# A change to a kernel

A Trainium2 kernel in Tile for eight cores. Each change is traced through the code before it is run; then its result is given, and at the end why.

## The inputs

From the reference program:

~~~python
D_MODEL = 2048
BATCH = 1
SEQ = 256
DEPTH = 1
CHUNK = 64
Q_BLOCK = 128
MIX_WIDTH = D_MODEL
ATTN_WIDTH = MIX_WIDTH // 2
RET_WIDTH = MIX_WIDTH - ATTN_WIDTH
ATTN_HEADS = 8
HEAD_DIM = ATTN_WIDTH // ATTN_HEADS
KV_HEADS = 2
KV_WIDTH = KV_HEADS * HEAD_DIM
IDX_HEADS = 16
IDX_DIM = 64
TOPK_MAX = 256
RET_HEADS = 8
RET_DK = RET_WIDTH // RET_HEADS
RET_DV = RET_WIDTH // RET_HEADS
ROT_BASE = 10000.0
N_GROUPS = 4
EXPERTS_PER_GROUP = 8
N_EXPERTS = N_GROUPS * EXPERTS_PER_GROUP
TOP_EXPERTS = 2
EXPERT_FF = D_MODEL // 4
EPS = 1e-6
IN_SPLITS = (ATTN_WIDTH, KV_WIDTH, KV_WIDTH,
             IDX_HEADS * IDX_DIM, IDX_DIM, IDX_HEADS,
             RET_WIDTH, RET_WIDTH, RET_WIDTH, RET_WIDTH)
IN_WIDTH = sum(IN_SPLITS)
kernel_name = "hybrid_dsa_retention_hmoe"
_drawn_inputs = setup_float32
def setup_float32(seed: int = 0) -> dict:
    key = jax.random.key(0)
    ks = jax.random.split(key, 16)
    f32 = jnp.float32
    def nrm(k, shape, fan_in):
        return jax.random.normal(k, shape, f32) * (fan_in ** -0.5)
    def gain(k, shape):
        return 1.0 + 0.01 * jax.random.normal(k, shape, f32)
    return {
        "x": jax.random.normal(ks[0], (BATCH, SEQ, D_MODEL), f32),
        "norm1_g": gain(ks[1], (DEPTH, D_MODEL)),
        "w_in": nrm(ks[2], (DEPTH, D_MODEL, IN_WIDTH), D_MODEL),
        "q_norm_g": gain(ks[3], (DEPTH, HEAD_DIM)),
        "k_norm_g": gain(ks[4], (DEPTH, HEAD_DIM)),
        "idx_k_ln_w": gain(ks[5], (DEPTH, IDX_DIM)),
        "idx_k_ln_b": 0.01 * jax.random.normal(ks[6], (DEPTH, IDX_DIM), f32),
        "ret_norm_g": gain(ks[7], (DEPTH, RET_WIDTH)),
        "w_out": nrm(ks[8], (DEPTH, MIX_WIDTH, D_MODEL), MIX_WIDTH),
        "norm2_g": gain(ks[9], (DEPTH, D_MODEL)),
        "w_group": nrm(ks[10], (DEPTH, D_MODEL, N_GROUPS), D_MODEL),
        "w_router": nrm(ks[11], (DEPTH, N_GROUPS, D_MODEL, EXPERTS_PER_GROUP), D_MODEL),
        "w1": nrm(ks[12], (DEPTH, N_EXPERTS, D_MODEL, EXPERT_FF), D_MODEL),
        "w3": nrm(ks[13], (DEPTH, N_EXPERTS, D_MODEL, EXPERT_FF), D_MODEL),
        "w2": nrm(ks[14], (DEPTH, N_EXPERTS, EXPERT_FF, D_MODEL), EXPERT_FF),
    }
def setup_float32(seed=0):
    import zlib
    import numpy as np
    out = dict(_drawn_inputs(seed))
    spreads = {}
    factors = {'q_norm_g': 5.297,
     'k_norm_g': 6.074,
     'idx_k_ln_b': 4.309,
     'ret_norm_g': 4.447,
     'norm2_g': 3.047}
    for name, (base, spread) in spreads.items():
        noise = np.random.default_rng([zlib.crc32(name.encode()), seed]).standard_normal(out[name].shape)
        drawn = base * np.exp(spread * noise) if base else spread * noise
        out[name] = __import__('jax').numpy.asarray(drawn.astype(out[name].dtype))
    for name, factor in factors.items():
        out[name] = (out[name] * factor).astype(out[name].dtype)
    return out
def setup_inputs():
    return {k: jnp.asarray(v).astype(jnp.bfloat16) for k, v in setup_float32(0).items()}
~~~

## The kernel

This version passes the check below. Parts that the changes do not touch are left out, as marked.

~~~python
import ml_dtypes
import numpy as np
import concourse.bass as bass
from concourse import mybir
from concourse.replica_groups import get_cc_xor_peer_info
F32 = mybir.dt.float32
BF16 = mybir.dt.bfloat16
A = mybir.AluOpType
AF = mybir.ActivationFunctionType
AX = mybir.AxisListType
BF16_NP = ml_dtypes.bfloat16
GROUPS = [list(range(8))]
EPS = 1e-6
NEG = -1.0e30
DEPTH = 4
CAP = 32
def input_shard_spec():
    return {}
def _tables():
    half = 64
    inv = (1.0 / (np.float32(10000.0) ** np.linspace(0.0, 1.0, half, dtype=np.float32))).astype(np.float32)
    ang = (np.arange(256, dtype=np.float32)[:, None] * inv[None, :]).astype(np.float32)
    c, s = np.cos(ang.astype(np.float64)), np.sin(ang.astype(np.float64))
    rot = np.stack([c, s]).reshape(2, 2, 128, 64).transpose(2, 0, 1, 3).reshape(128, 256).astype(np.float32)
    lg = np.log1p(-np.exp2(-5.0 - np.arange(8)))
    core = []
    for r in range(8):
        half_of = np.zeros((128, 2), np.float32)
        half_of[:, r // 4] = 1.0
        vis = np.where(np.arange(4) <= r // 2, 0.0, NEG)
        vis = np.broadcast_to(vis, (128, 4))
        n = np.arange(256).reshape(2, 128).T
        gq = np.exp(lg[r] * n)
        gk = np.exp(-lg[r] * n) * 128.0 ** -0.5
        core.append(np.concatenate([half_of, vis, gq, gk], 1).astype(np.float32))
    return rot, np.stack(core)
C_ID, C_ONE, C_CAU, C_G4, C_IO, C_F32, C_UP, C_SS, C_SH = 0, 128, 256, 384, 512, 544, 544, 672, 736
K_SEL, K_VIS, K_GQ, K_GK, K_N = 0, 2, 6, 8, 10
def kernel(tc, ins, outs):
    nc = tc.nc
    V, S, PE, G = nc.vector, nc.scalar, nc.tensor, nc.gpsimd
    rot_np, core_np = _tables()
    rot_d = nc.inline_tensor(rot_np, "tab_rot")
    core_d = nc.inline_tensor(core_np, "tab_core")
    pid = nc.partition_id()
    x_d = ins["x"][0]
    win = ins["w_in"][0]
    wout_d = ins["w_out"][0]
    with tc.sbuf_pool(name="sb", bufs=1) as sb, tc.psum_pool(name="pp", bufs=6) as pp, tc.psum_pool(name="pq", bufs=1) as pq:
        def T(name, shape, dt, off):
            return sb.tile(shape, dt, name=name, offset=off)
        def PS(shape, dt=F32, own=None):
            if own is None:
                full = pp.tile([128, 512], F32, name="bank", tag="bank")
            else:
                full = pq.tile([128, 512], F32, name=own, tag=own)
            n = int(np.prod(shape[1:]))
            if dt == F32:
                ap = full[0:shape[0], 0:n]
            else:
                ap = full[:].bitcast(dt)[0:shape[0], 0:n]
            if len(shape) == 3:
                ap = ap.rearrange("p (a b) -> p a b", a=shape[1])
            elif len(shape) == 4:
                ap = ap.rearrange("p (a b c) -> p a b c", a=shape[1], b=shape[2])
            return ap
        WB = 16384
        W0 = 65152
        wt = []
        for e in range(4):
            where = [W0 + (3 * e + i) * WB for i in range(3)] if e < 3 else [None, W0, None]
            wt.append([T(f"w{i}_{e}", [128, 16, 512] if i < 2 else [128, 4, 2048], BF16, where[i]) if where[i] is not None else None for i in range(3)])
        w2c = T("w2c", [128, 8, 4, 256], BF16, W0 + WB)
        split = [T("w0_3a", [128, 8, 512], BF16, 9216), T("w0_3b", [128, 8, 512], BF16, 30720)]
        def wcols(e, i, a, b):
            if e == 3 and i == 0:
                return split[a // 8][:, a % 8:a % 8 + b - a, :]
            return wt[e][i][:, a:b, :]
        E2 = W0 + 2 * 3 * WB
        xth = T("xth", [128, 16, 256], BF16, E2)
        xtl = T("xtl", [128, 16, 256], BF16, E2 + 8192)
        wr = T("wr", [128, 16, 512], BF16, E2 + 16384)
        o = E2 + 2 * WB
        qi = T("qi", [128, 8, 64], F32, o)
        tqs = T("tqs", [128, 256], F32, o + 2048)
        kT = T("kT", [128, 2, 256], F32, o + 3072)
        kTs = T("kTs", [128, 512], F32, o + 5120)
        ikn = T("ikn", [128, 2, 128], F32, o + 7168)
        ikT = T("ikT", [128, 256], F32, o + 8192)
        rd = T("rd", [128, 4, 256], F32, o + 9216)
        sc = T("sc", [128, 256], F32, o + 13312)
        mb = T("mb", [128, 256], F32, o + 14336)
        m8 = T("m8", [128, 8], F32, o + 15360)
        cstb = T("cstb", [128, C_SH], BF16, 0)
        cst = T("cst", [128, C_F32], F32, 1472)
        csn = T("csn", [128, 256], F32, 3648)
        cor = T("cor", [128, K_N], F32, 5696)
        vecT = T("vecT", [128, 32], F32, 5984)
        wrt = T("wrt", [128, 2, 36], F32, 6112)
        st = T("st", [128, 64], F32, 6400)
        st2 = T("st2", [128, 64], F32, 6656)
        g2b = T("g2b", [128, 256], F32, 6912)
        vrw2 = T("vrw2", [8, 128], BF16, 8896)
        vrow = T("vrow", [32, 128], BF16, 7936)
        wrb = T("wrb", [128, 4, 2, 8], BF16, 8192)
        wgb = T("wgb", [128, 2, 4], BF16, 8320)
        g2r = T("g2r", [1, 256], BF16, 8352)
        g2p = T("g2p", [128, 2], BF16, 9152)
        wsel = T("wsel", [128, 4], F32, 8864)
        xt = T("xt", [128, 2, 2048], BF16, 9216)
        wk = T("wk", [128, 16, 80], BF16, 17408)
# ... lines 112 to 129 left out
        with nc.allow_low_precision("bf16 hi/lo pairs and expert activations"):
            V.memset(warm[:], 0.0)
            V.memset(cstb[:], 1.0)
            ident = cst[:, C_ID:C_ID + 128]
            ones = cst[:, C_ONE:C_ONE + 128]
            identb = cstb[:, C_ID:C_ID + 128]
            oneb, upb = cstb[:, C_ONE:C_ONE + 128], cstb[:, C_UP:C_UP + 128]
            ssb = cstb[:, C_SS:C_SS + 64]
            cau, g4 = cst[:, C_CAU:C_CAU + 128], cst[:, C_G4:C_G4 + 128]
            iota1 = cst[:, C_IO:C_IO + 32]
            G.affine_select(identb, oneb, [[1, 128]], A.is_equal, 0.0, base=0, channel_multiplier=-1)
            G.affine_select(upb, oneb, [[1, 128]], A.is_gt, 0.0, base=0, channel_multiplier=-1)
            G.affine_select(cau, oneb, [[1, 128]], A.is_ge, 0.0, base=0, channel_multiplier=-1)
            G.iota(iota1, [[1, 32]], base=1, channel_multiplier=0, allow_small_or_imprecise_dtypes=True)
            G.memset(ones, 1.0)
            G.tensor_copy(ident, identb)
            G.tensor_tensor(ssb, identb[:, 0:64], identb[:, 64:128], A.add)
            G.tensor_tensor(g4[:, 0:64], ident[:, 0:64], ident[:, 64:128], A.add)
            G.tensor_tensor(g4[:, 0:32], g4[:, 0:32], g4[:, 32:64], A.add)
            for i in range(1, 4):
                G.tensor_copy(g4[:, 32 * i:32 * i + 32], g4[:, 0:32])
            wps_ = PS([128, 512])
            for _ in range(12):
                PE.matmul(wps_, warm[:, 0:128], warm[:], start=True, stop=True)
            nc.sync.dma_start(out=xt[:, 0, :], in_=x_d[0:128, :])
            nc.sync.dma_start(out=vrow[0:16, :], in_=ins["norm1_g"][0].rearrange("(a b) -> a b", b=128))
            nc.sync.dma_start(out=xt[:, 1, :], in_=x_d[128:256, :])
            def load_cols(w, start, n):
                nc.sync.dma_start(out=w[:], in_=win[:, bass.ds(start, n)].rearrange("(j p) f -> p j f", p=128))
            stream = []
            small = [
                (cor[:], core_d[bass.ds(pid, 1), :, :].rearrange("o p f -> p (o f)")),
                (vrw2[2:3, :].rearrange("p (r d) -> p r d", r=2), ins["idx_k_ln_w"][:, :].unsqueeze(1).broadcast_to([1, 2, 64])),
                (vrw2[3:4, :].rearrange("p (r d) -> p r d", r=2), ins["idx_k_ln_b"][:, :].unsqueeze(1).broadcast_to([1, 2, 64])),
                (vrw2[0:1, :], ins["q_norm_g"][:, :]),
                (vrw2[1:2, :], ins["k_norm_g"][:, :]),
                (vrw2[4:5, :], ins["ret_norm_g"][:, bass.ds(pid * 128, 128)]),
                (csn[:], rot_d[:, :]),
                (g2p[:], ins["norm2_g"][0, bass.ds(pid * 256, 256)].rearrange("(p a) -> p a", a=2)),
                (g2r[:], ins["norm2_g"][:, bass.ds(pid * 256, 256)]),
                (wgb[:], ins["w_group"][0, bass.ds(pid * 256, 256), :].rearrange("(p a) g -> p a g", a=2)),
                (wrb[:], ins["w_router"][0, :, bass.ds(pid * 256, 256), :].rearrange("g (p a) e -> p g a e", a=2)),
            ]
            def load_small():
                if small:
                    out, in_ = small.pop(0)
                    nc.sync.dma_start(out=out, in_=in_)
            def put(out, in_):
                d = nc.sync.dma_start(out=out, in_=in_)
                if len(stream) >= DEPTH:
                    tc.add_manual_dep(d.ins, stream[-DEPTH].ins.name, mybir.DependencyInfo(mybir.DependencyClass.Sync, mybir.DependencyReason.DATA))
                stream.append(d)
                load_small()
# ... lines 183 to 188 left out
            for c in range(4):
                for h in range(2):
                    put(wr[:, 4 * c:4 * c + 4, 256 * h:256 * h + 256], win[512 * c:512 * c + 512, bass.ds((pid // 2) * 256 + (pid % 2) * 2048 + 2640 + 1024 * h, 256)].rearrange("(j p) f -> p j f", p=128))
            def load_expert(e, which=(0, 1, 2)):
                for i in which:
                    load_part(e, i)
            def load_part(e, i, chunks=range(8)):
                src = ins[("w1", "w3", "w2")[i]][0, bass.ds(pid * 4 + e, 1), :, :].rearrange("o (j p) f -> p (o j) f", p=128)
                for c in chunks:
                    if i < 2:
                        put(wcols(e, i, 2 * c, 2 * c + 2), src[:, 2 * c:2 * c + 2, :])
                    else:
                        n, f = c // 2, 2 * (c % 2)
                        put(wt[e][i][:, f:f + 2, 512 * n:512 * n + 512], src[:, f:f + 2, 512 * n:512 * n + 512])
            def load_w2c():
                for r in range(4):
                    put(w2c[:, r], ins["w2"][0, 4 * r + 3, :, bass.ds(pid * 256, 256)].rearrange("(j p) f -> p j f", p=128))
                last = ins["w2"][0, 16:32, :, bass.ds(pid * 256, 256)].rearrange("(r e) f c -> e f r c", e=4)
                for f in range(4):
                    put(w2c[:, 4:8, f, :], last[3, 128 * f:128 * f + 128])
            def keep_warm(n):
                fill = PS([128, 512])
                for _ in range(n):
                    PE.matmul(fill, cstb[:, 0:128], cstb[:, 128:640], start=True, stop=True)
            junk = T("junk", [128, 2048], BF16, 30720)
            S.preload_act_table_set("natural_log_exp_and_others")
            eps_t = st[:, 63:64]
            V.memset(eps_t, EPS)
            def rsqrt(out, in_, scale, refine=None):
                S.activation(out, in_, AF.Ln, bias=eps_t, scale=scale)
                S.activation(out, out, AF.Exp, scale=-0.5)
            def sigmoid(out, in_):
                S.activation(out, in_, AF.Exp, scale=-1.0)
                V.tensor_scalar(out, out, 1.0, 1.0e18, A.add, A.min)
                S.activation(out, out, AF.Ln)
                S.activation(out, out, AF.Exp, scale=-1.0)
            def late(i, anchor=None):
                tc.add_manual_dep(i.ins, (anchor or last_x).ins.name, mybir.DependencyInfo(mybir.DependencyClass.NoSync, mybir.DependencyReason.DATA))
            vps = PS([128, 16], BF16)
            PE.transpose(vps, vrow[0:16, :], identb[0:16, 0:16])
            V.tensor_copy(vecT[:, 0:16], vps)
            g1T, qg, kg, lnw, lnb, rg_ = vecT[:, 0:16], vecT[:, 16:17], vecT[:, 17:18], vecT[:, 18:19], vecT[:, 19:20], vecT[:, 20:21]
            S.activation(junk[:], xt[:, 0, :], AF.Square, accum_out=st[:, 0:1])
            for k in range(16):
                tp = PS([128, 256], BF16)
                for t in range(2):
                    PE.transpose(tp[:, 128 * t:128 * t + 128], xt[:, t, 128 * k:128 * k + 128], identb)
                last_h = S.activation(xth[:, k, :], tp, AF.Copy, scale=g1T[:, k:k + 1])
                last_x = V.scalar_tensor_tensor(xtl[:, k, :], tp, g1T[:, k:k + 1], xth[:, k, :], A.mult, A.subtract)
            late(S.activation(junk[:], xt[:, 1, :], AF.Square, accum_out=st[:, 1:2]), last_h)
            rsqrt(st[:, 2:4], st[:, 0:2], 1.0 / 2048)
            V.tensor_scalar(st[:, 4:6], st[:, 0:2], EPS / 2048, EPS * EPS, A.mult, A.add)
            rstd1 = [st[:, 2:3], st[:, 3:4]]
            def project(w, n, evac):
                ps = [PS([128, n]) for _ in range(2)]
                for k in range(16):
                    for t in range(2):
                        for h, xx in enumerate((xth, xtl)):
                            PE.matmul(ps[t], xx[:, k, 128 * t:128 * t + 128], w[:, k, :], start=(k == 0 and h == 0), stop=(k == 15 and h == 1))
                for t in range(2):
                    evac(t, ps[t])
            def ag(dst, src, pat):
                with tc.collective(replica_groups=GROUPS, alternate_barrier_sems=True, shared_outs=[dst], sems=1) as cc:
                    (sem,) = cc.sems
                    inc = cc.remote_dma_broadcast_einops(dst, src, remote_sem=sem, repeat=pat)
                    cc.wait_inc(sem, inc, acquire=[dst])
            def a2a(dst, src, pat):
                with tc.collective(replica_groups=GROUPS, alternate_barrier_sems=True, shared_outs=[dst], sems=1) as cc:
                    (sem,) = cc.sems
                    inc = cc.remote_dma_broadcast_einops(dst, src, remote_sem=sem, rearrange=pat)
                    cc.wait_inc(sem, inc, acquire=[dst])
            load_expert(0)
            def evacK(t, ps):
                S.activation(pjK[:, t, :], ps, AF.Copy, scale=rstd1[t])
            mid_engines = {mybir.EngineType.PE, mybir.EngineType.DVE, mybir.EngineType.Activation}
            def project_qi(b):
                ps = PS([128, 256])
                for k in range(16):
                    for h, xx in enumerate((xth, xtl)):
                        PE.matmul(ps, wqi[:, k, 128 * b:128 * b + 128], xx[:, k, :], start=(k == 0 and h == 0), stop=(k == 15 and h == 1))
                V.tensor_copy(qis[:, :, b, :], ps.rearrange("p (s q) -> p s q", s=8))
            project(wk, 80, evacK)
# ... lines 271 to 275 left out
            for c in range(4):
                put(wo[:, 4 * c:4 * c + 4, :], wo_src[:, 4 * c:4 * c + 4, :])
            load_expert(1)
            csq = T("csq", [128, 2, 2, 2, 64], F32, 13312)
            sel = T("sel", [128, 2, 32], F32, 51264)
            rep = T("rep", [128, 2, 4, 32], F32, o + 2048)
            rps = [PS([128, 512], own=f"rp{t}") for t in range(2)]
            ret_left = [(k, t, h) for t in range(2) for k in range(16) for h in range(2)]
            def ret_mm(n):
                for _ in range(min(n, len(ret_left))):
                    k, t, h = ret_left.pop(0)
                    PE.matmul(rps[t], (xth, xtl)[h][:, k, 128 * t:128 * t + 128], wr[:, k, :], start=(k == 0 and h == 0), stop=(k == 15 and h == 1), skip_group_check=True)
            bst = st2[:, 0:12].rearrange("p (t s) -> p t s", t=2)
            mv = st2[:, 12:16].rearrange("p (t s) -> p t s", t=2)
            vis = cor[:, K_VIS:K_VIS + 4]
            with tc.manual_schedule(engines=mid_engines):
                vps2 = PS([128, 5], BF16)
                PE.transpose(vps2, vrw2[0:5, :], identb[0:5, 0:5])
                V.tensor_copy(vecT[:, 16:21], vps2)
                for t in range(2):
                    V.tensor_scalar(sel[:, t, :], ident[:, bass.ds((pid % 4) * 32, 32)], cor[:, K_SEL + t:K_SEL + t + 1], None, A.mult)
                    V.tensor_copy(rep[:, t], sel[:, t].unsqueeze(1).broadcast_to([128, 4, 32]))
                    V.tensor_scalar(sele[:, t, :], sel[:, t, :], st[:, 4 + t:5 + t], None, A.mult)
                ret_mm(6)
                wps = PS([128, 16])
                for t in range(2):
                    PE.matmul(wps, rep[:, t].rearrange("p a b -> p (a b)"), recvK[:, t, 624:640], start=(t == 0), stop=(t == 1))
                for t in range(2):
                    V.bn_stats(bst[:, t], recvK[:, t, 560:624])
                    V.bn_aggr(mv[:, t], bst[:, t])
                rsqrt(st2[:, 16:18], mv[:, :, 1], 1.0)
                V.tensor_scalar(st2[:, 28:30], mv[:, :, 1], EPS, None, A.add)
                for p4 in range(4):
                    src = wps[32 * p4:32 * p4 + 32, :].rearrange("p (h q o) -> p q o h", h=2, q=4, o=2)[:, p4]
                    V.tensor_scalar(wsel[32 * p4:32 * p4 + 32, :].rearrange("p (o h) -> p o h", o=2), src, 1.0 / 32.0, None, A.mult)
                V.tensor_tensor(st2[:, 30:32], st2[:, 16:18], st2[:, 16:18], A.mult)
                V.tensor_tensor(st2[:, 30:32], st2[:, 30:32], st2[:, 28:30], A.mult)
                V.tensor_scalar(st2[:, 30:32], st2[:, 30:32], -0.5, 1.5, A.mult, A.add)
                V.tensor_tensor(st2[:, 16:18], st2[:, 16:18], st2[:, 30:32], A.mult)
                S.copy(kvc[:].rearrange("p t (r c) -> p t r c", r=7), recvK[:].rearrange("p t (r c) -> p t r c", r=8)[:, :, 0:7, 0:74])
                eps_ = PS([128, 32])
                for t in range(2):
                    PE.matmul(eps_, ones, sele[:, t, :], start=(t == 0), stop=(t == 1))
                ret_mm(6)
                kps = PS([128, 256])
                for t in range(2):
                    for d in range(2):
                        V.tensor_scalar(ikn[:, t, 64 * d:64 * d + 64], recvK[:, t, 560:624], mv[:, t, 0:1], st2[:, 16 + t:17 + t], A.subtract, A.mult)
                    PE.transpose(kps[:, 128 * t:128 * t + 128], ikn[:, t, :], ident)
                V.tensor_scalar(ikT[:], kps, lnw, lnb, A.mult, A.add)
                V.tensor_copy(eB[:], eps_)
                ktp = PS([128, 2, 256])
# ... lines 328 to 336 left out
                S.activation(ktsf, ktpf, AF.Square)
                S.copy(ktf, ktpf)
                for od in range(2):
                    for hf in range(2):
# ... lines 341 to 343 left out
                nk = PS([128, 512])
                PE.matmul(nk, ones, ktsf, start=True, stop=True)
                sps = PS([128, 256])
                for i in range(4):
# ... lines 348 to 352 left out
                nq = PS([128, 256])
                PE.matmul(nq, ones, tqsf, start=True, stop=True)
                V.tensor_tensor(sc[:].rearrange("p (c k) -> p c k", c=4), sps.rearrange("p (c k) -> p c k", c=4), vis.unsqueeze(2).broadcast_to([128, 4, 64]), A.add)
                for r in range(8):
                    V.max(m8[:], sc[:])
                    V.match_replace(sc[:], m8[:], sc[:], -3.0e38)
                V.tensor_scalar(mb[:], sc[:], -2.0e38, NEG, A.is_gt, A.mult)
                V.scalar_tensor_tensor(tqsf.rearrange("p (a b) -> p a b", a=8), nq.rearrange("p (a b) -> p a b", a=8), 1.0 / 128, eB[:].unsqueeze(1).broadcast_to([128, 8, 32]), A.mult, A.add)
                S.activation(tqsf, tqsf, AF.Ln)
                S.activation(tqsf, tqsf, AF.Exp, scale=-0.5)
# ... lines 363 to 369 left out
                def evac_ret(t):
                    src = rps[t].rearrange("p (k h f) -> p k h f", k=2, h=2)
                    V.tensor_scalar(rsrc[:, t, :, :], src[:, :, bass.ds((pid + 1) % 2, 1), :].rearrange("p k o f -> p k (o f)"), rstd1[t], None, A.mult)
                    S.activation(rbuf[:, 0, t, :, :], src[:, :, bass.ds(pid % 2, 1), :].rearrange("p k o f -> p k (o f)"), AF.Copy, scale=rstd1[t])
                evac_ret(0)
                sm = T("sm", [128, 2, 256], F32, o + 5120)
                V.scalar_tensor_tensor(sm[:], sp, 128.0 ** -0.5, mb[:].unsqueeze(1).broadcast_to([128, 2, 256]), A.mult, A.add)
                V.tensor_reduce(st2[:, 20:22], sm[:], AX.X, A.max, negate=True)
                pr = T("pr", [128, 2, 256], F32, o + 9216)
                for g in range(2):
                    S.activation(pr[:, g, :], sm[:, g, :], AF.Exp, bias=st2[:, 20 + g:21 + g], accum_out=st2[:, 22 + g:23 + g])
                V.reciprocal(st2[:, 24:26], st2[:, 22:24])
                for g in range(2):
                    V.tensor_scalar(pr[:, g, :], pr[:, g, :], st2[:, 24 + g:25 + g], None, A.mult)
                for i in range(2):
                    for t in range(2):
                        V.tensor_scalar(csq[:, i, :, t, :], csn[:].rearrange("p (c t d) -> p c t d", c=2, t=2)[:, :, t, :], cor[:, K_GQ + 2 * i + t:K_GQ + 2 * i + t + 1], None, A.mult)
                evac_ret(1)
                ptp = PS([128, 2, 2, 128])
                for kt in range(2):
                    for g in range(2):
                        PE.transpose(ptp[:, kt, g, :], pr[:, g, 128 * kt:128 * kt + 128], ident)
                pT = T("pT", [128, 2, 2, 128], F32, o + 11264)
                S.copy(pT[:], ptp)
                ops = PS([128, 2, 128])
                for g in range(2):
                    for kt in range(2):
                        PE.matmul(ops[:, g, :], kvc[:, kt, 256 + 128 * g:384 + 128 * g], pT[:, kt, g, :], start=(kt == 0), stop=(kt == 1))
                opf = ops.rearrange("p a b -> p (a b)")
                S.copy(sA[:, 0, :], opf)
                V.tensor_tensor(sA[:, 1, :], opf, sA[:, 0, :], A.subtract)
            theirs = rbuf[:, 1].rearrange("p t k f -> p (t k f)")
            with tc.collective(replica_groups=GROUPS, alternate_barrier_sems=True, shared_outs=[theirs], sems=1) as cc:
# ... lines 403 to 416 left out
            with tc.manual_schedule(engines=mid_engines):
                def mine(ti):
                    return rbuf[:, bass.ds((pid + ti // 2) % 2, 1), :, ti % 2, :].rearrange("p o t c -> p (o t) c")
                rth = T("rth", [128, 2, 128], F32, 27648 + 512)
                S.activation(rth[:], mine(3), AF.Exp, scale=-1.0)
                rqk = T("rqk", [128, 2, 256], F32, 32768)
                rot = [[a.rearrange("p t (h d) -> p t h d", h=2) for a in (mine(i), ro1[:, i], ro2[:, i])] for i in range(2)]
                for i, (rv, r1, r2) in enumerate(rot):
                    V.tensor_tensor(r1, rv, csq[:, i, 0].unsqueeze(2).broadcast_to([128, 2, 2, 64]), A.mult)
                    V.tensor_tensor(r2, rv, csq[:, i, 1].unsqueeze(2).broadcast_to([128, 2, 2, 64]), A.mult)
                S.copy(rr[:, 0], mine(2))
                for i, (rv, r1, r2) in enumerate(rot):
                    for h in range(2):
                        V.tensor_tensor(r1[:, :, h, :], r1[:, :, h, :], r2[:, :, 1 - h, :], A.subtract if h == 0 else A.add)
                    rtp = PS([128, 256])
                    for t in range(2):
                        PE.transpose(rtp[:, 128 * t:128 * t + 128], ro1[:, i, t, :], ident)
                    S.copy(rqk[:, i, :], rtp)
                V.tensor_scalar(rth[:], rth[:], 1.0, 1.0e18, A.add, A.min)
                S.activation(rth[:], rth[:], AF.Ln)
                S.activation(rth[:], rth[:], AF.Exp, scale=-1.0)
# ... lines 438 to 442 left out
                V.tensor_tensor(inn[:, 0:128], inp[0][:, 0:128], cau, A.mult)
                S.copy(inn[:, 128:256], inp[0][:, 128:256])
                V.tensor_tensor(inn[:, 256:384], inp[1], cau, A.mult)
                gps = PS([128, 256])
                PE.matmul(gps, cstb[0:1, C_ONE:C_ONE + 128], g2r[:], start=True, stop=True)
                V.tensor_tensor(wrt[:, :, 0:4], wgb[:], g2p[:].unsqueeze(2).broadcast_to([128, 2, 4]), A.mult)
                V.tensor_tensor(wrt[:, :, 4:36].rearrange("p a (g e) -> p a g e", g=4), wrb[:].rearrange("p g a e -> p a g e"), g2p[:].unsqueeze(2).unsqueeze(2).broadcast_to([128, 2, 4, 8]), A.mult)
                V.tensor_copy(g2b[:], gps)
                rop = PS([128, 2, 128])
                PE.matmul(rop[:, 0, :], inn[:, 0:128], rr[:, 0, 0, :], start=True, stop=True)
                PE.matmul(rop[:, 1, :], inn[:, 128:256], rr[:, 0, 0, :], start=True, stop=False)
                PE.matmul(rop[:, 1, :], inn[:, 256:384], rr[:, 0, 1, :], start=False, stop=True)
                rsq = T("rsq", [128, 2, 128], F32, 36864)
# ... lines 456 to 485 left out
            with tc.manual_schedule(engines=mid_engines):
                left = [(t, r, l) for t in range(2) for r in range(8) for l in range(2)]
                def out_mm(n):
                    for _ in range(n):
                        t, r, l = left.pop(0)
                        PE.matmul(mps[t], rD[:, r, l, 128 * t:128 * t + 128], wo[:, 8 + r, :], start=False, stop=(r == 7 and l == 1), skip_group_check=True)
                xtp = [PS([128, 2, 128]) for _ in range(2)]
                lps = PS([128, 2, 36])
                def gain(t):
                    V.tensor_tensor(x2[:, t, :], mps[t], xsl[:, t, :], A.add)
                    S.activation(junk2[:], x2[:, t, :], AF.Square, accum_out=Lp[:, t, 36:37])
                def turn(t):
                    for d in range(2):
                        PE.transpose(xtp[t][:, d, :], x2[:, t, :].rearrange("p (c a) -> p a c", a=2)[:, d, :], ident)
                    S.copy(xg2T[:, t, :], xtp[t].rearrange("p d c -> p (d c)"))
                def logits(t):
                    for d in range(2):
                        PE.matmul(lps[:, t, :], xg2T[:, t, 128 * d:128 * d + 128], wrt[:, d, :], start=(d == 0), stop=(d == 1))
# ... lines 504 to 590 left out
            def s1_mm(e):
                pa = PS([128, 512])
                for k in range(8):
                    for kh in range(2):
                        for w in range(2):
                            j = 2 * kh + w
                            PE.matmul(pa[32 * j:32 * j + 32, :], XgT[:, 8 * kh + k, 32 * e:32 * e + 32], wcols(e, w, 8 * kh + k, 8 * kh + k + 1)[:, 0, :], start=(k == 0), stop=(k == 7), tile_position=(0, 32 * j))
                S.copy(ab[e % 2][:], pa)
            def s1_act(e):
                i = e % 2
                pt = PS([128, 4, 64])
                for f in range(4):
                    PE.matmul(pt[:, f, :], ab[i][:, 128 * f:128 * f + 128], ssb, start=True, stop=True)
                V.tensor_copy(tb[i][:], pt[:, :, 32:64])
                sigmoid(th[i][:], pt[:, :, 0:32])
                V.tensor_tensor(tb[i][:], tb[i][:], pt[:, :, 0:32], A.mult)
                V.tensor_tensor(mid[e][:], th[i][:], tb[i][:], A.mult)
            def stage2(Y, ns):
                for n in ns:
                    py = PS([96, 512])
                    for f in range(4):
                        for e in range(3):
                            PE.matmul(py[32 * e:32 * e + 32, :], mid[e][:, f, :], wt[e][2][:, f, 512 * n:512 * n + 512], start=(f == 0), stop=(f == 3), tile_position=(0, 32 * e))
                    if n % 2:
                        S.copy(Y[:, 512 * n:512 * n + 512], py)
                    else:
                        V.tensor_copy(Y[:, 512 * n:512 * n + 512], py)
            CG = T("CG", [128, 2, 32, 32], BF16, 47104)
            for t in range(2):
                V.tensor_tensor(CG[:, t], posm[:, t, :].unsqueeze(2).broadcast_to([128, 32, 32]), iota1.unsqueeze(1).broadcast_to([128, 32, 32]), A.is_equal)
                G.tensor_tensor(CG[:, t], CG[:, t], comb[:, t, :].unsqueeze(2).broadcast_to([128, 32, 32]), A.mult)
            CG3 = T("CG3", [128, 2, 8, 32], BF16, 51712)
            for t in range(2):
                G.tensor_copy(CG3[:, t], CG[:, t].rearrange("p (r e) s -> p r e s", r=8)[:, :, 3, :])
            B = W0 + 3 * WB
# ... lines 626 to 632 left out
            with tc.manual_schedule(engines=mid_engines):
                s1_mm(2)
                s1_act(1)
            recvM = T("recvM", [128, 8, 4, 32], BF16, B + 8192)
            Yc = T("Yc", [128, 2, 256], BF16, B + 12288)
            CT3 = T("CT3", [128, 2, 256], BF16, B + 14336)
            recvY = T("recvY", [96, 8, 256], BF16, B + 20480)
            CT = T("CT", [96, 8, 256], BF16, 21504)
            def transposed(dst, n, src):
                for h in range(4):
                    cp = PS([n, 2, 256], BF16)
                    for r in range(2):
                        for t in range(2):
                            PE.transpose(cp[:, r, 128 * t:128 * t + 128], src(2 * h + r, t), identb)
                    S.copy(dst[:, 2 * h:2 * h + 2, :], cp)
            with tc.manual_schedule(engines=mid_engines):
                s1_act(2)
                transposed(CT, 96, lambda r, t: CG[:, t, 4 * r:4 * r + 3, :].rearrange("p e s -> p (e s)"))
                Y = T("Y", [96, 2048], BF16, 47104)
                stage2(Y, range(3))
            fp = [PS([128, 256], own=f"rp{t}") for t in range(2)]
            with tc.collective(replica_groups=GROUPS, alternate_barrier_sems=True, shared_outs=[recvY[:], recvM[:]], sems=2) as cc:
                sy, sm_ = cc.sems
                with tc.manual_schedule(engines=mid_engines):
                    cp = PS([128, 2, 256], BF16)
                    for g in range(2):
                        for t in range(2):
                            PE.transpose(cp[:, g, 128 * t:128 * t + 128], CG3[:, t, 4 * g:4 * g + 4, :].rearrange("p e s -> p (e s)"), identb)
                    S.copy(CT3[:], cp)
                    s1_mm(3)
                    s1_act(3)
                    stage2(Y, range(3, 4))
                    keep_warm(9)
                im = cc.remote_dma_broadcast_einops(recvM[:].rearrange("p r f s -> p r (f s)"), mid[3][:].rearrange("p f s -> p (f s)"), remote_sem=sm_, repeat="R p f -> S p R f")
                iy = cc.remote_dma_broadcast_einops(recvY[:], Y[:].rearrange("p (s c) -> p s c", s=8), remote_sem=sy, rearrange="R p S c -> S p R c")
                cc.wait_inc(sy, iy, acquire=[recvY[:]])
                cc.wait_inc(sm_, im, acquire=[recvM[:]])
            def share(g, f):
                for j in range(4):
                    PE.matmul(py[g][32 * j:32 * j + 32, :], recvM[:, 4 * g + j, f, :], w2c[:, 4 * g + j, f, :], start=(f == 0), stop=(f == 3), tile_position=(0, 32 * j))
            def settle(g):
                S.copy(Yc[:, g, :], py[g])
            with tc.manual_schedule(engines=mid_engines):
                py = [PS([128, 256]) for _ in range(2)]
                for f in range(4):
                    share(0, f)
                settle(0)
                for t in range(2):
                    for r in range(8):
                        PE.matmul(fp[t], CT[:, r, 128 * t:128 * t + 128], recvY[:, r, :], start=(r == 0), stop=False, skip_group_check=True)
                for t in range(2):
                    PE.matmul(fp[t], CT3[:, 0, 128 * t:128 * t + 128], Yc[:, 0, :], start=False, stop=False, skip_group_check=True)
                for f in range(3):
                    share(1, f)
                share(1, 3)
                settle(1)
            recvF = [T(f"recvF{t}", [128, 2048], BF16, B + 4096 * t) for t in range(2)]
            with tc.collective(replica_groups=GROUPS, alternate_barrier_sems=True, shared_outs=[recvF[0][:], recvF[1][:]], sems=2) as cc:
                incs = []
                for t in range(2):
                    PE.matmul(fp[t], CT3[:, 1, 128 * t:128 * t + 128], Yc[:, 1, :], start=False, stop=True, skip_group_check=True)
                    V.tensor_tensor(fin[:, t, :], fp[t], x2[:, t, :], A.add)
                    incs.append(cc.remote_dma_broadcast_einops(recvF[t][:], fin[:, t, :], remote_sem=cc.sems[t], repeat="R p c -> S p (R c)"))
                for t in range(2):
                    cc.wait_inc(cc.sems[t], incs[t], acquire=[recvF[t][:]])
            for t in range(2):
                eng = nc.sync if t == 0 else S
                eng.dma_start(out=outs[0][0, 128 * t:128 * t + 128, :], in_=recvF[t][:])
            INT_OK = "a count of at most 256 tokens"
            most = nc.values_load(cnt[0:1, 0:1], min_val=0, max_val=256, skip_runtime_bounds_check_because=INT_OK)
            with tc.If(most > CAP):
                FX = T("FX", [128, 2, 2048], BF16, W0)
                FT = T("FT", [128, 16, 256], BF16, W0 + 8192)
                fw = [T(f"fw{i}", [128, 16, 512] if i < 2 else [128, 4, 2048], BF16, W0 + (WB, 2 * WB, 6 * WB)[i]) for i in range(3)]
                acc = T("acc", [128, 2, 2048], F32, W0 + 5 * WB)
                outb = T("outb", [128, 2, 2048], BF16, W0 + 7 * WB)
# ... lines 709 to 712 left out
                oc = T("oc", [128, 2], F32, 13568)
                V.tensor_scalar(ow[:], posm[:], float(CAP), None, A.is_gt)
                V.tensor_tensor(ow[:], ow[:], comb[:], A.mult)
                for t in range(2):
                    V.tensor_scalar(FX[:, t, :], recvX[:, t, :], rt[:, t:t + 1], None, A.mult)
                    V.tensor_copy(acc[:, t, :], recvF[t][:])
                for k in range(16):
                    tp = PS([128, 256], BF16)
                    for t in range(2):
                        PE.transpose(tp[:, 128 * t:128 * t + 128], FX[:, t, 128 * k:128 * k + 128], identb)
                    S.copy(FT[:, k, :], tp)
                with tc.For_i(0, 32) as e:
                    n_e = nc.values_load(cnt[0:1, bass.ds(e + 1, 1)], min_val=0, max_val=256, skip_runtime_bounds_check_because=INT_OK)
                    with tc.If(n_e > CAP):
# ... lines 727 to 730 left out
                        for t in range(2):
# ... lines 732 to 735 left out
                            S.activation(sg[:], hp[0], AF.Exp, scale=-1.0)
                            V.tensor_scalar(sg[:], sg[:], 1.0, None, A.add)
                            V.reciprocal(sg[:], sg[:])
                            V.tensor_tensor(sg[:], sg[:], hp[0], A.mult)
                            V.tensor_tensor(sg[:], sg[:], hp[1], A.mult)
                            V.tensor_scalar(fm[:], sg[:], oc[:, t:t + 1], None, A.mult)
                            tp = PS([128, 4, 128], BF16)
                            for f in range(4):
                                PE.transpose(tp[:, f, :], fm[:, 128 * f:128 * f + 128], identb)
                            V.tensor_copy(fmT[:], tp)
                            for n in range(4):
                                yp = PS([128, 512])
                                for f in range(4):
                                    PE.matmul(yp, fmT[:, f, :], fw[2][:, f, 512 * n:512 * n + 512], start=(f == 0), stop=(f == 3))
                                V.tensor_tensor(acc[:, t, 512 * n:512 * n + 512], acc[:, t, 512 * n:512 * n + 512], yp, A.add)
                for t in range(2):
                    S.copy(outb[:, t, :], acc[:, t, :])
                    nc.sync.dma_start(out=outs[0][0, 128 * t:128 * t + 128, :], in_=outb[:, t, :])
~~~

## The check

Each version is built for the chip and then run in the instruction-level simulator with its race detector on. The run must end, and the outputs must be finite and agree with the reference within bounds. A version can fail by a data race, a semaphore race, a deadlock, NaN or inf, wrong values, a read of memory that it has not written, or a refusal by the build. The simulator fills memory that was never written with NaN and refuses most reads of bytes that still belong to an earlier tile. Tile gives a tile its slot at its first write; tiles of one tag take their slots in the order in which the code first writes them, while other ready work may be reordered; a deadlock over slots is found when the kernel is built.

## Change 1, to the kernel above

~~~diff
--- before.py
+++ after.py
@@ -21,7 +21,8 @@
     inv = (1.0 / (np.float32(10000.0) ** np.linspace(0.0, 1.0, half, dtype=np.float32))).astype(np.float32)
     ang = (np.arange(256, dtype=np.float32)[:, None] * inv[None, :]).astype(np.float32)
     c, s = np.cos(ang.astype(np.float64)), np.sin(ang.astype(np.float64))
-    rot = np.stack([c, s]).reshape(2, 2, 128, 64).transpose(2, 0, 1, 3).reshape(128, 256).astype(np.float32)
+    rot = np.concatenate([c[:128], s[:128]], 1).astype(np.float32)
+    turn = np.concatenate([c[128:129], s[128:129]], 1).astype(np.float32)
     lg = np.log1p(-np.exp2(-5.0 - np.arange(8)))
     core = []
     for r in range(8):
@@ -33,13 +34,14 @@
         gq = np.exp(lg[r] * n)
         gk = np.exp(-lg[r] * n) * 128.0 ** -0.5
         core.append(np.concatenate([half_of, vis, gq, gk], 1).astype(np.float32))
-    return rot, np.stack(core)
+    return rot, turn, np.stack(core)
 C_ID, C_ONE, C_CAU, C_G4, C_IO, C_F32, C_UP, C_SS, C_SH = 0, 128, 256, 384, 512, 544, 544, 672, 736
 K_SEL, K_VIS, K_GQ, K_GK, K_N = 0, 2, 6, 8, 10
 def kernel(tc, ins, outs):
     nc = tc.nc
     V, S, PE, G = nc.vector, nc.scalar, nc.tensor, nc.gpsimd
-    rot_np, core_np = _tables()
+    rot_np, turn_np, core_np = _tables()
+    turn_d = nc.inline_tensor(turn_np, "tab_turn")
     rot_d = nc.inline_tensor(rot_np, "tab_rot")
     core_d = nc.inline_tensor(core_np, "tab_core")
     pid = nc.partition_id()
@@ -93,7 +95,9 @@
         m8 = T("m8", [128, 8], F32, o + 15360)
         cstb = T("cstb", [128, C_SH], BF16, 0)
         cst = T("cst", [128, C_F32], F32, 1472)
-        csn = T("csn", [128, 256], F32, 3648)
+        csn = T("csn", [128, 2, 2, 64], F32, 3648)
+        rotr = T("rotr", [1, 128], F32, o + 13312)
+        rotm = T("rotm", [128, 2, 2, 64], F32, o + 14336)
         cor = T("cor", [128, K_N], F32, 5696)
         vecT = T("vecT", [128, 32], F32, 5984)
         wrt = T("wrt", [128, 2, 36], F32, 6112)
@@ -164,7 +168,8 @@
                 (vrw2[0:1, :], ins["q_norm_g"][:, :]),
                 (vrw2[1:2, :], ins["k_norm_g"][:, :]),
                 (vrw2[4:5, :], ins["ret_norm_g"][:, bass.ds(pid * 128, 128)]),
-                (csn[:], rot_d[:, :]),
+                (csn[:, 0], rot_d[:, :].rearrange("p (c d) -> p c d", c=2)),
+                (rotr[:], turn_d[:, :]),
                 (g2p[:], ins["norm2_g"][0, bass.ds(pid * 256, 256)].rearrange("(p a) -> p a", a=2)),
                 (g2r[:], ins["norm2_g"][:, bass.ds(pid * 256, 256)]),
                 (wgb[:], ins["w_group"][0, bass.ds(pid * 256, 256), :].rearrange("(p a) g -> p a g", a=2)),
@@ -204,8 +209,10 @@
                 for r in range(4):
                     put(w2c[:, r], ins["w2"][0, 4 * r + 3, :, bass.ds(pid * 256, 256)].rearrange("(j p) f -> p j f", p=128))
                 last = ins["w2"][0, 16:32, :, bass.ds(pid * 256, 256)].rearrange("(r e) f c -> e f r c", e=4)
-                for f in range(4):
+                for f in range(3):
                     put(w2c[:, 4:8, f, :], last[3, 128 * f:128 * f + 128])
+                for h in range(2):
+                    put(w2c[:, 4 + 2 * h:6 + 2 * h, 3, :], last[3, 384:512, 2 * h:2 * h + 2])
             def keep_warm(n):
                 fill = PS([128, 512])
                 for _ in range(n):
@@ -297,6 +304,12 @@
                     V.tensor_copy(rep[:, t], sel[:, t].unsqueeze(1).broadcast_to([128, 4, 32]))
                     V.tensor_scalar(sele[:, t, :], sel[:, t, :], st[:, 4 + t:5 + t], None, A.mult)
                 ret_mm(6)
+                bps = PS([128, 2, 64])
+                PE.matmul(bps.rearrange("p c d -> p (c d)"), ones[0:1, :], rotr[:], start=True, stop=True)
+                for i in range(2):
+                    V.tensor_tensor(rotm[:, i], csn[:, 0], bps[:, i:i + 1, :].broadcast_to([128, 2, 64]), A.mult)
+                V.tensor_tensor(csn[:, 1, 0, :], rotm[:, 0, 0, :], rotm[:, 1, 1, :], A.subtract)
+                V.tensor_tensor(csn[:, 1, 1, :], rotm[:, 0, 1, :], rotm[:, 1, 0, :], A.add)
                 wps = PS([128, 16])
                 for t in range(2):
                     PE.matmul(wps, rep[:, t].rearrange("p a b -> p (a b)"), recvK[:, t, 624:640], start=(t == 0), stop=(t == 1))
@@ -383,7 +396,7 @@
                     V.tensor_scalar(pr[:, g, :], pr[:, g, :], st2[:, 24 + g:25 + g], None, A.mult)
                 for i in range(2):
                     for t in range(2):
-                        V.tensor_scalar(csq[:, i, :, t, :], csn[:].rearrange("p (c t d) -> p c t d", c=2, t=2)[:, :, t, :], cor[:, K_GQ + 2 * i + t:K_GQ + 2 * i + t + 1], None, A.mult)
+                        V.tensor_scalar(csq[:, i, :, t, :], csn[:, t], cor[:, K_GQ + 2 * i + t:K_GQ + 2 * i + t + 1], None, A.mult)
                 evac_ret(1)
                 ptp = PS([128, 2, 2, 128])
                 for kt in range(2):
@@ -669,7 +682,7 @@
                 cc.wait_inc(sm_, im, acquire=[recvM[:]])
             def share(g, f):
                 for j in range(4):
-                    PE.matmul(py[g][32 * j:32 * j + 32, :], recvM[:, 4 * g + j, f, :], w2c[:, 4 * g + j, f, :], start=(f == 0), stop=(f == 3), tile_position=(0, 32 * j))
+                    PE.matmul(py[g][32 * j:32 * j + 32, :], recvM[:, 4 * g + j, f, :], w2c[:, 4 * g + j, f, :], start=(f == 0), stop=(f == 3 - g), tile_position=(0, 32 * j))
             def settle(g):
                 S.copy(Yc[:, g, :], py[g])
             with tc.manual_schedule(engines=mid_engines):
@@ -677,20 +690,39 @@
                 for f in range(4):
                     share(0, f)
                 settle(0)
-                for t in range(2):
+                MT = T("MT", [128, 128], BF16, B + 13312)
+                PT = T("PT", [128, 4, 256], BF16, B + 10240)
+                mtp = PS([128, 128], BF16)
+                V.tensor_copy(PT[:, 0, 0:128].rearrange("p (r s) -> p r s", r=4), recvM[:, 4:8, 3, :])
+                PE.transpose(mtp, PT[:, 0, 0:128], identb)
+                V.tensor_copy(MT[:], mtp)
+                def earlier(t):
                     for r in range(8):
                         PE.matmul(fp[t], CT[:, r, 128 * t:128 * t + 128], recvY[:, r, :], start=(r == 0), stop=False, skip_group_check=True)
+                def latest(t, h, stop=False):
+                    for r in (2 * h, 2 * h + 1):
+                        PE.matmul(fp[t], PT[:, r, 128 * t:128 * t + 128], w2c[:, 4 + r, 3, :], start=False, stop=(stop and r == 2 * h + 1), skip_group_check=True)
+                earlier(0)
+                for h in range(2):
+                    pt_ = PS([128, 2, 256])
+                    for r in (2 * h, 2 * h + 1):
+                        PE.matmul(pt_[:, r % 2, :], MT[32 * r:32 * r + 32, :], CT3[32 * r:32 * r + 32, 1, :], start=True, stop=True, tile_position=(32 * r, 0))
+                    (S.copy if h == 0 else V.tensor_copy)(PT[:, 2 * h:2 * h + 2, :], pt_)
+                earlier(1)
                 for t in range(2):
                     PE.matmul(fp[t], CT3[:, 0, 128 * t:128 * t + 128], Yc[:, 0, :], start=False, stop=False, skip_group_check=True)
                 for f in range(3):
                     share(1, f)
-                share(1, 3)
                 settle(1)
+                for t in range(2):
+                    latest(t, 0)
+                for t in range(2):
+                    PE.matmul(fp[t], CT3[:, 1, 128 * t:128 * t + 128], Yc[:, 1, :], start=False, stop=False, skip_group_check=True)
             recvF = [T(f"recvF{t}", [128, 2048], BF16, B + 4096 * t) for t in range(2)]
             with tc.collective(replica_groups=GROUPS, alternate_barrier_sems=True, shared_outs=[recvF[0][:], recvF[1][:]], sems=2) as cc:
                 incs = []
                 for t in range(2):
-                    PE.matmul(fp[t], CT3[:, 1, 128 * t:128 * t + 128], Yc[:, 1, :], start=False, stop=True, skip_group_check=True)
+                    latest(t, 1, stop=True)
                     V.tensor_tensor(fin[:, t, :], fp[t], x2[:, t, :], A.add)
                     incs.append(cc.remote_dma_broadcast_einops(recvF[t][:], fin[:, t, :], remote_sem=cc.sems[t], repeat="R p c -> S p (R c)"))
                 for t in range(2):
~~~

### Trace

1. The diff, in order.
 - `_tables`: `rot` becomes [128,256→128], and a new row `turn` is [1,128]. `turn_d` is a new inline tensor.
 - `csn` becomes [128,2,2,64], with the same 1024 bytes at 3648. `rotr` is at o+13312 (512 bytes) and `rotm` at o+14336 (1024 bytes).
 - The small-load list grows from 11 to 12 entries.
 - `load_w2c`: the f=3 load is split into two puts.
 - First mid section: new bank tile `bps`, one matmul, four vector ops.
 - `csq` reads `csn[:, t]`.
 - `share`: the stop index becomes 3-g.
 - Tail: tiles `MT` and `PT`, bank tiles `mtp` and two `pt_`, functions `earlier` and `latest`. `share(1, 3)` is removed and the fp stop moves.

2. Do the rotation values come out right? `bps` is ones[0:1].T @ rotr, so every partition holds cos128 in row 0 and sin128 in row 1. `rotm[:, i]` is (c,s) of position p times row i. `csn[:,1,0]` = c·c128 − s·s128 and `csn[:,1,1]` = s·c128 + c·s128, the angle-sum identities for position 128+p. For t=0, `csn[:, 0]` is the loaded table; for t=1, the computed one. Both are [128,2,64], matching `csq[:, i, :, t, :]`. The separate float32 rounding of the angles differs by about 1e-5, so the values stand.

3. Are the operands and bytes legal? The products take one SBUF and one PSUM input, as VectorE requires. `rotr` occupies o+13312..13824, inside `sc`; `rotm` occupies o+14336..15360, exactly `mb`'s span, and `m8` begins at o+15360. `V.tensor_tensor(sc[:]...` and `V.tensor_scalar(mb[:]...` come later on the same ordered vector stream, after the last `rotm` read. The matmul on `rotr` feeds those earlier vector ops. The printed tiles therefore do not cross; an omitted tile at o+13312 cannot be examined.

4. Does `rotr` get loaded? Each `put` pops one entry. The eight `wr` puts and the 24 puts of `load_expert(0)` already exceed 12. `rotr` is entry 8, and its matmul has a tracked dependence on that DMA.

5. Can `bps` lock the six bank slots? First writes run vps2, bps, wps, eps_, kps, ktp. `bps` is released by two vector products, which stand before `bn_stats` and depend on no later PE work. A seventh tile can take the place of `vps2`, whose copy is earlier still. No cycle appears.

6. `w2c`: `last[3, 384:512, 2h:2h+2]` is [128,2,256]; the destinations are r=4..5 and 6..7 at f=3. All four are covered, and `latest` reads exactly `w2c[:, 4 + r, 3, :]`.

7. Is the algebra of the tail complete? `share(1,f)` runs f=0,1,2; stop is at f == 2 because 3−1=2. For g=0 stop stays at 3. The missing f=3 term equals the sum over r of P_r.T @ w2c, with P_r[f,token] = the sum over s of recvM·CT3. `PT[:, 0, 0:128]` gathers recvM as (r s), and the transpose gives `MT[(r s), f]`. The matmul of `MT[32r:32r+32]` ([32,128]) with `CT3[32r:32r+32,1,:]` ([32,256]) yields [128,256]. `latest(t,0)` adds r=0,1 and `latest(t,1)` adds r=2,3. Each contribution enters once; only the last has stop.

8. Space in the tail: recvM spans B+8192..10240, PT ..12288, Yc ..13312, MT ..13568, CT3 from 14336. recvF spans B..8192. They touch but do not overlap. Overwriting `PT[:, 0:2]` comes after `pt_`, which needs MT, which needs the transpose that read PT; that chain closes the reuse.

9. Bank slots in the tail: the first writes are py[0], mtp, pt_ (h=0), pt_ (h=1), py[1], five tiles. Each has a copy that depends only on earlier PE work. fp[0] and fp[1] are in their own banks, with start only at r==0 of `earlier`.

10. How do the two matmuls of one `pt_` meet? `pt_ = PS([128, 2, 256])` is 2048 bytes, one whole bank. Trip h=0 writes `pt_[:, 0, :]` with `tile_position=(0, 0)` and `pt_[:, 1, :]` with (32, 0). Trip h=1 writes its bank from (64, 0) and (96, 0). Both outputs span all 128 partitions, hence the same four quadrants. The columns are disjoint (0–255, 256–511).

11. Is the pair in step 10 ordered? Nothing stands between the two issues. The second reads MT and CT3 rows already available and writes other columns, so no data dependence makes it wait. The Trainium skill's tensor-engine page says tiles in distinct row groups run concurrently, with starts about 4 ns apart; starting and finishing in program order does not stop their streams overlapping. The PSUM page says different row tiles must not access one bank at once, that software has to synchronise them, and that such writes into one bank × quadrant raise a collision even at different addresses, from four fp32 columns per matmul. Here there are 256.

12. Does Tile close it? For two TensorE instructions in one bank of one tile it supplies queue order only, which explicitly does not suffice across row tiles; the page's advice is to give each row tile its own PSUM tile. Here two row tiles share `pt_`. The older tiled matmuls printed here, `share`, `s1_mm` and `stage2`, use (0, 32j), which are column tiles on different partition quadrants and are permitted in one bank. The new form is therefore different in kind, and the suspicion stands.

13. Could start flags also spoil `pt_`? The second start=True clears bits over the bank but not data, and neither half accumulates further. The values would be sound if the accesses were serial.

14. Weighing: the rotation, the split contraction, spaces and slots close. The row-tile pair in one bank is met in both h trips, on every schedule, because the PE order is fixed there. The forecast is a PSUM bank conflict at the second `pt_` matmul of h=0; the remaining doubt is whether the checker models concurrency of row tiles.

Verdict before the run: it fails with a data race (chance of passing: 27 in 100).

### Result

The version failed with a data race.

~~~text
concourse.bass_interp.WorkerRaceCondition: Worker process crashed during simulation: 1 (exit code 1), 2 (exit code 1), 3 (exit code 1), 4 (exit code 1), 5 (exit code 1), 6 (exit code 1), 7 (exit code 1), 8 (exit code 1)
Worker 1 raised bass_rust.PsumBankConflict: PSUM bank conflict (core 0): PE WRITE(bank_2036) and the earlier PE WRITE(bank_2036) both use PSUM bank 0, partitions 0-31, and nothing orders them: the earlier instruction is PE instruction #1482 and engine PE is only synchronized with PE instructions through #1464. PSUM collision: two Tensor Engine matmuls from different row tiles (stationary operands at SBUF partitions 0 and 32, tiling mode 32x128) write the same PSUM bank quadrant (partitions 0-127 and 0-127) without ordering. The PE array runs different row tiles of one tiling mode concurrently; [cut]
Prior Instruction I-2037 :  PE Matmult out=[dt.float32@bank_2036_set:[[512, 128], [1, 256]]] in=[dt.bfloat16@CT3_1829_set+256:[[512, 32], [1, 256]], dt.bfloat16@MT_2022_set:[[128, 32], [1, 128]]] start_tensor_calc=True stop_tensor_calc=True tile_size=(32, 128) tile_position=(0, 0) ldweights=False  layer=timed_kernel
Current Instruction I-2038 :  PE Matmult out=[dt.float32@bank_2036_set+256:[[512, 128], [1, 256]]] in=[dt.bfloat16@CT3_1829_set+16640:[[512, 32], [1, 256]], dt.bfloat16@MT_2022_set+4096:[[128, 32], [1, 128]]] start_tensor_calc=True stop_tensor_calc=True tile_size=(32, 128) tile_position=(32, 0) ldweights=False  update:S[PE_88]+=10 layer=timed_kernel
Prior Instruction Traceback:
File "kernel.py", line 709, in kernel
PE.matmul(pt_[:, r % 2, :], MT[32 * r:32 * r + 32, :], CT3[32 * r:32 * r + 32, 1, :], start=True, stop=True, tile_position=(32 * r, 0))
~~~

## Trying a fix

Steps 10 to 12 found this fault. I-2037 at tile_position (0, 0) and I-2038 at (32, 0) are r=0 and r=1 of the first `pt_`, both in `bank_2036`; PE is synchronized only through #1464, before #1482. Each row tile needs its own PSUM tile.

~~~diff
--- before.py
+++ after.py
@@ -704,9 +704,8 @@
                         PE.matmul(fp[t], PT[:, r, 128 * t:128 * t + 128], w2c[:, 4 + r, 3, :], start=False, stop=(stop and r == 2 * h + 1), skip_group_check=True)
                 earlier(0)
-                for h in range(2):
-                    pt_ = PS([128, 2, 256])
-                    for r in (2 * h, 2 * h + 1):
-                        PE.matmul(pt_[:, r % 2, :], MT[32 * r:32 * r + 32, :], CT3[32 * r:32 * r + 32, 1, :], start=True, stop=True, tile_position=(32 * r, 0))
-                    (S.copy if h == 0 else V.tensor_copy)(PT[:, 2 * h:2 * h + 2, :], pt_)
+                for r in range(4):
+                    pt_ = PS([128, 256])
+                    PE.matmul(pt_, MT[32 * r:32 * r + 32, :], CT3[32 * r:32 * r + 32, 1, :], start=True, stop=True, tile_position=(32 * r, 0))
+                    (S.copy if r < 2 else V.tensor_copy)(PT[:, r, :], pt_)
                 earlier(1)
                 for t in range(2):
~~~

Each row tile now writes a live bank tile of its own, and a slot can return to another row tile only after its copy, which waits for the matmul. First writes become py[0], mtp, four `pt_`, py[1]: seven over six slots, with py[0] released by `settle(0)`. No SBUF space changes. The first stop may have hidden a fault in the later sums or in space shared with left-out tiles; that doubt is modest. Chance of passing: 88 in 100.

The patched version passed the check.

The run confirms the forecast for the simulator: seven first writes fit the six slots, and no fault hidden behind the first stop appeared; the patched version was not run on a chip. The patch cures the fault, because the two row tiles no longer share a bank, and it adds no order between them. It gives up the shared bank and the paired copy: four bank tiles and four copies replace two of each. No other printed place needs mending.

## Why change 1 failed

The deciding rule is the one on the Trainium skill's PSUM page: different row tiles of one tiling mode must not write one bank quadrant unordered; they run concurrently, and queue order does not separate them.

Before the change, the tiled matmuls printed here, in `share`, `s1_mm` and `stage2`, used only row 0 with columns 32j. They all ran on one row tile, so queue order was enough.

A chip would be harmed: that page measured error 1004 at four or more fp32 columns per matmul, and here there are 256. This kernel itself was not run on a chip.

The trace in hindsight. The forecast was right. Steps 10 to 12 decided it, and step 14 even placed the pair in trip h=0, as the message does.

One step claims more than it shows. Step 3, which orders `rotr` and `rotm` only against `sc` and `mb`, says "The printed tiles therefore do not cross". `rotr` at o+13312 shares bytes with `sc`, `rotm` shares o+14336 to o+15360 with `mb`, and `wt[2][2]` at W0 + 8·WB, which is o, spans o to o+16384 and covers both. Only their times of use can differ; the step never weighed that weight tile.

The patched version keeps those placements, so its run settles that doubt for the simulator, and likewise the rotation values, slots and tail algebra. The checker does model concurrent row tiles.

To carry over. When a change adds matmuls of one tiling mode whose `tile_position` differs in the row, check that no two of different rows write the same PSUM bank and quadrant with only queue order between them; disjoint columns do not separate them, whereas a PSUM tile for each row tile does.
